# A change to a kernel

A Trainium2 kernel in raw Bass. Each change is traced through the code before it is run; then its result is given, and at the end why.

## The inputs

From the reference program:

~~~python
D_MODEL = 1024
BATCH = 1
SEQ = 256
DEPTH = 2
DEC_BATCH = 8
DEC_SEQ = 1
PAST_LEN = 1024
PAGE_SIZE = 128
HEAD_DIM = 64
MOBA_HEADS = 8
NSA_HEADS = 8
NSA_KV_HEADS = 2
NSA_GROUP = NSA_HEADS // NSA_KV_HEADS
ATTN_HEADS = MOBA_HEADS + NSA_HEADS
MOBA_BLOCK = 256
MOBA_TOPK = 3
CMP_BLOCK = 32
CMP_HIDDEN = 2 * HEAD_DIM
SEL_BLOCK = 64
SEL_TOPK = 16
WINDOW = 512
WIN_QBLOCK = 128
Q_CHUNK = 16
NUM_BUCKETS = 32
MAX_DISTANCE = 128
S5_GROUP_CH = 16
S5_GROUPS = D_MODEL // S5_GROUP_CH
S5_STATE = 64
DT_MIN = 0.001
DT_MAX = 0.1
D_FF = 4 * D_MODEL
N_ATTN_LAYERS = (DEPTH + 1) // 2
N_SSM_LAYERS = DEPTH // 2
MOBA_W = MOBA_HEADS * HEAD_DIM
NSA_Q_W = NSA_HEADS * HEAD_DIM
NSA_KV_W = NSA_KV_HEADS * HEAD_DIM
IN_COLS = 3 * MOBA_W + NSA_Q_W + 6 * NSA_KV_W + 3 * NSA_HEADS
SCALE = HEAD_DIM ** -0.5
EPS = 1e-6
kernel_name = "moba_nsa_s5_hybrid_step"
~~~

The reference program's inputs, by name, type and shape:

~~~text
x_prompt: float32 [1, 256, 1024]
x_sample: float32 [8, 1, 1024]
cache_moba_kv: float32 [1, 80, 128, 2, 8, 64]
cache_nsa_kv: float32 [1, 80, 128, 4, 2, 64]
state_nsa_win: float32 [1, 8, 512, 2, 2, 64]
state_s5: float32 [1, 8, 2, 64, 64]
page_table: int32 [8, 8]
c_prompt: float32 [1, 1024]
c_sample: float32 [8, 1024]
rel_bias: float32 [32, 16]
attn_norm_g: float32 [1, 1024]
attn_ada_w: float32 [1, 1024, 3072]
attn_ada_b: float32 [1, 3072]
attn_w_in: float32 [1, 1024, 2840]
attn_qk_g: float32 [1, 6, 64]
nsa_cmp_pos: float32 [1, 2, 32, 64]
nsa_cmp_w1: float32 [1, 2, 2048, 128]
nsa_cmp_w2: float32 [1, 2, 128, 64]
attn_w_out: float32 [1, 1024, 1024]
ssm_norm_g: float32 [1, 1024]
ssm_ada_w: float32 [1, 1024, 3072]
ssm_ada_b: float32 [1, 3072]
s5_a_re: float32 [1, 64, 64]
s5_a_im: float32 [1, 64, 64]
s5_log_dt: float32 [1, 64]
s5_b_re: float32 [1, 64, 64, 16]
s5_b_im: float32 [1, 64, 64, 16]
s5_c_re: float32 [1, 64, 16, 64]
s5_c_im: float32 [1, 64, 16, 64]
s5_d: float32 [1, 1024]
s5_w_glu: float32 [1, 1024, 2048]
mlp_norm_g: float32 [2, 1024]
mlp_ada_w: float32 [2, 1024, 3072]
mlp_ada_b: float32 [2, 3072]
mlp_w1: float32 [2, 1024, 4096]
mlp_w2: float32 [2, 4096, 1024]
~~~

## The kernel

This version passes the check below. Parts that the changes do not touch are left out, as marked.

~~~python
from contextlib import ExitStack
import concourse.bass as bass
from concourse import mybir
F32 = mybir.dt.float32
I32 = mybir.dt.int32
ALU = mybir.AluOpType
ACT = mybir.ActivationFunctionType
AX = mybir.AxisListType.X
DS = bass.DynSlice
P = 128
D = 1024
KC = D // P
TP, TS = 256, 8
T = TP + TS
PAST, PAGE = 1024, 128
PAGES = PAST // PAGE
# ... lines 17 to 20 left out
MQ, MK, MV, NQ, KCMP, VCMP, KSEL, VSEL, KWIN, VWIN, GATE = 0, 512, 1024, 1536, 2048, 2176, 2304, 2432, 2560, 2688, 2816
# ... lines 22 to 33 left out
C_ID, C_MB, C_G, C_DM, C_AM, C_NI, C_MC, C_OM, C_GT, C_JM, C_SL, C_ALL = 0, 128, 130, 138, 146, 150, 154, 162, 226, 290, 294, 303
TWO_PI_A, TWO_PI_B, TWO_PI_C = 6.28125, 0.0019350051879882812, 3.019916050561733e-07
ROUND = 12582912.0
def at(ap, *dims):
    return bass.AP(tensor=ap.tensor, offset=ap.offset, ap=[list(ap.ap[0])] + [list(d) for d in dims])
# ... lines 39 to 44 stand in the diff
def panel_full(seq):
    return 16 * (seq // SLOTS + 1)
def mlp_full(n):
# ... lines 48 to 50 left out
KVS = 8
KV_CMP, KV_MK, KV_MV, KV_SK, KV_WK, KV_SV, KV_WV, KV_END = 0, 32, 96, 160, 176, 184, 200, 208
def kv_full_value(seq):
    total = 0
    for n in range(seq % KVS, seq + 1, KVS):
        total += 32 if n < KV_MK else 64 if KV_SK <= n < KV_WK or KV_SV <= n < KV_WV else 16
    return total
class Signals:
    def __init__(self, sem):
# ... lines 60 to 67 left out
        self.small_tr = sem("small_tr")
# ... lines 69 to 82 left out
        self.mods_ready = sem("mods_ready")
# ... lines 84 to 110 left out
        self.mx_tr = sem("mx_tr")
# ... lines 112 to 115 left out
        self.p_ready = sem("p_ready")
        self.l_done = sem("l_done")
        self.pv_done = sem("pv_done")
        self.osum_ready = sem("osum_ready")
# ... lines 120 to 124 left out
        self.cp_ready = sem("cp_ready")
# ... lines 126 to 139 left out
        self.dve_step = sem("dve_step")
# ... lines 141 to 175 left out
        self.win_log = sem("win_log")
        self.bias_nsa = sem("bias_nsa")
# ... lines 178 to 187 left out
def program(nc, I, O):
    scratch = nc.dram_tensor("toeplitz_rows", [16, 384], F32).ap()
    with ExitStack() as ctx:
# ... lines 191 to 198 left out
        ones = sb("ones", [P, P])
        cst = sb("cst", [P, C_ALL])
# ... lines 201 to 208 left out
        def take(n, rows=P):
            a = arena[0:rows, used[0]:used[0] + n]
            used[0] += n
            return a
        z = take(2 * IN_COLS).rearrange("p (t c) -> p t c", t=2)
        zs = take(IN_COLS, TS)
        kv = take(KVS * 512).rearrange("p (s c) -> p s c", s=KVS)
        pbuf = take(2304)
        qb = take(8 * 512).rearrange("p (b c) -> p b c", b=8)
        bias = take(8 * 256).rearrange("p (h k) -> p h k", h=8)
        kvc = take(512)
        qkT = take(2048)
        qkg = take(384).rearrange("p (i d) -> p i d", i=6)
        spt = take(1536)
# ... lines 223 to 229 stand in the diff
        nmin, lrow, wrow = take(8), take(8), take(8)
        ssc, cw, m16, l16, s4 = take(8), take(16), take(16), take(16), take(256, 8)
        pcT = take(512, 8)
        dm, gt, s32 = take(8), take(8), take(32)
# ... lines 234 to 242 left out
        sqf = sq[:, :, :].rearrange("p k t -> p (k t)")
# ... lines 244 to 250 left out
        hs32 = pbuf[:, 2048:2304].rearrange("p (k b) -> p k b", k=KC)
        pairs = arena[:, 0:8192]
# ... lines 253 to 259 stand in the diff
        actT = take(32 * T).rearrange("p (f t) -> p f t", f=32)
        BT = take(LAG * 2048).rearrange("p (e r k n) -> p e r k n", e=4, r=2, k=8)
        cosT = take(NT * STEPS).rearrange("p (e k t) -> p e k t", e=4, k=8)
        sinT = take(NT * STEPS).rearrange("p (e k t) -> p e k t", e=4, k=8)
# ... lines 264 to 287 left out
        X = arena[:, 0:NT * 2 * (STEPS + 1)].rearrange("p (q r t) -> p q r t", q=NT, r=2)
# ... lines 289 to 293 left out
        psum = ctx.enter_context(nc.psum_tensor("psum", [P, 8, 512], F32))
        bank = [psum[:, i, :] for i in range(8)]
        N = Signals(sem)
        ring_full = [sem(f"ring_full{i}") for i in range(SLOTS)]
        mlp_full_at = [sem(f"mlp_full{i}") for i in range(SLOTS)]
        kv_full = [sem(f"kv_full{i}") for i in range(KVS)]
        kv_free = [sem(f"kv_free{i}") for i in range(KVS)]
        block = ctx.enter_context(nc.Block())
        def pages_at(first, n):
            _, values = nc.values_load_multi_w_load_instructions(pt[0:1, DS(first, n)], [mybir.EngineType.SP], min_val=0, max_val=POOL - 1)
            return [DS(v, 1) for v in values]
        toeplitz = [bass.AP(tensor=scratch.tensor, offset=h0_ * 384, ap=[[1, P], [384, 8], [1, 256]]) for h0_ in (0, 8)]
        @block.sync
        def _(sp):
            sp.dma_start(pt[:], I["page_table"].rearrange("b (o p) -> o (b p)", o=1)).then_inc(N.c_loaded, 16)
            sp.dma_start(crow[0:1, :], I["c_prompt"]).then_inc(N.c_loaded, 16)
            sp.dma_start(crow[1:9, :], I["c_sample"]).then_inc(N.c_loaded, 16)
            sp.dma_start(cst[:], I["c_cst"]).then_inc(N.c_loaded, 16)
            for t in range(2):
                sp.dma_start(xrow[t], I["x_prompt"][0, t * P:(t + 1) * P, :]).then_inc(N.x_loaded, 16)
            sp.dma_start(xrow[2], I["x_sample"].rearrange("b t d -> (b t) d")).then_inc(N.x_loaded, 16)
# ... lines 315 to 329 left out
            for dst, src in small:
                sp.dma_start(dst, src).then_inc(N.small_loaded, 16)
            sp.wait_ge(N.c_loaded, 64)
            moba = I["cache_moba_kv"][0].rearrange("n p a h d -> n p (a h d)")
            nsa = I["cache_nsa_kv"][0].rearrange("n p a h d -> n p (a h d)")
            def moba_units(first, col, runs):
                with sp.Fori(0, TS) as r:
                    found = runs(r)
                    for j in range(KVS):
# ... lines 339 to 360 stand in the diff
                        found = pages_at(r * 16 + u * 2, 8)
                    sp.wait_ge(kv_free[u], r + 1)
                    for g in range(2):
                        sp.dma_start(kv[:, u, 256 * g:256 * g + 256], nsa[found[2 * (u % 4) + g], :, 0:256].rearrange("n p c -> (n p) c")
                                     ).then_inc(kv_full[u], 16)
            cmp_units(0)
            cmp_units(1)
            sp.wait_ge(N.bias_ev, 1)
            sp.dma_start(scratch, tz).then_inc(N.tz_stored, 16)
            sp.wait_ge(N.tz_stored, 16)
# ... lines 371 to 385 stand in the diff
                (s5row[:, 0, :], I["s5_a_re"][0].rearrange("(q j) n -> q (j n)", j=2)),
                (s5row[:, 1, :], I["s5_a_im"][0].rearrange("(q j) n -> q (j n)", j=2)),
# ... lines 388 to 397 left out
            for n, (dst, src) in enumerate(loads):
                sp.dma_start(dst, src).then_inc(N.s5_rows_loaded if n < 4 else N.s5_loaded, 16)
            sp.dma_start(O["win_sample"][0, :, 0:511].rearrange("b t a k d -> b (t a k d)"),
                         I["state_nsa_win"][0, :, 1:512].rearrange("b t a k d -> b (t a k d)")).then_inc(N.y_stored, 16)
            sp.wait_ge(N.fin_ev, 2)
            sp.dma_start(O["s5_prompt"][0, 0].rearrange("r (q j) n -> (r q) (j n)", j=2), finrow[0:64, 0, :]).then_inc(N.y_stored, 16)
            sp.dma_start(O["s5_sample"][0].rearrange("(a b) r (q j) n -> (b r q) a (j n)", b=2, j=2), finrow[:, 1:5, :]).then_inc(N.y_stored, 16)
            for t in range(3):
                sp.wait_ge(N.y_out_ev, 2 * (t + 1))
                dst = O["y_prompt"][0, t * P:(t + 1) * P, :] if t < 2 else O["y_sample"].rearrange("b t d -> (b t) d")
                sp.dma_start(dst, yrow[0:P if t < 2 else TS, t, :]).then_inc(N.y_stored, 16)
            sp.wait_ge(N.y_stored, 16 * 6)
        @block.gpsimd
        def _(pool):
            nc.gpsimd.memset(ones[:], 1.0).then_inc(N.ones_made, 1)
# ... lines 413 to 478 left out
        def pairs_of(n, e, h):
            return at(pairs[64 * e:64 * e + 64, 2048 * h + 8 * (n % (2 * KVS)):], (4096, 2), (P, 16), (1, 8))
# ... lines 481 to 492 stand in the diff
            return late1[:, i % 2]
        GROUPS = ((0, 16, 0), (NQ, 8, 16), (KSEL, 2, 24), (KWIN, 2, 26))
# ... lines 495 to 499 left out
        def _(pe):
# ... lines 501 to 507 left out
            def x_turn():
                pe.wait_ge(N.x_loaded, 48)
                for k in range(KC):
                    if k >= 2:
                        pe.wait_ge(N.x_ev, k - 1)
                    for t in range(3):
                        rows = P if t < 2 else TS
                        last = tr(bank[2 + k % 2][:, P * t:P * t + rows], xrow[t][:, P * k:P * k + P], rows)
                    last.then_inc(N.x_tr, 1)
            def small_turn():
# ... lines 518 to 520 left out
                tr(bank[6][:, 136:168], posrow, 32).then_inc(N.small_tr, 1)
# ... lines 522 to 556 left out
            def squares_part(n, k):
                cols = TP if n else T
# ... lines 559 to 561 left out
                if k == KC - 1:
                    if n:
                        pe.wait_ge(N.x_ready, n)
                        for g in range(4):
                            rows = slice(32 * g, 32 * g + 32)
# ... lines 567 to 681 left out
            mm(bank[0][:, 0:512], ones[:], s_raw, start=True, stop=True).then_inc(N.gate_sum, 1)
# ... lines 683 to 691 left out
            pe.wait_ge(N.cmp_ev, 4 * KVS + 1)
# ... lines 693 to 705 left out
            own_m, own_s, own_w = own[:, 0:64], own[:, 64:128], own[:, 128:192]
            def sums_max(br, last_dim, mine):
                pe.wait_ge(N.mx_in, br + 1)
                out = max_of(br)
                last = tr(out[0:64, 0:P], last_dim)
                if mine is not None:
                    last = tr(out[0:64, P:P + 8], mine, 8)
                last.then_inc(N.mx_tr, 1)
            def sums_spread(br):
                pe.wait_ge(N.mx_diag, br + 1)
                mm(spread_of(br), ones[0:64, :], diag, start=True, stop=True).then_inc(N.mx_bc, 1)
# ... lines 717 to 732 stand in the diff
            sums(0, own_m)
            def p_of(half, b4, pg):
                return pbuf[:, 1024 * half + 256 * b4 + 32 * pg:1024 * half + 256 * b4 + 32 * pg + 32]
            def moba_pv(r):
                for j in range(KVS):
                    seq, half, pg = KV_MV + KVS * r + j, j % 2, 4 * (r % 2) + j // 2
                    rows = slice(64 * half + 32 * (pg % 2), 64 * half + 32 * (pg % 2) + 32)
                    pe.wait_ge(kv_full[seq % KVS], kv_full_value(seq))
                    mm(bank[5][rows, 0:512], p_of(half, r // 2, pg), kv[:, seq % KVS, :],
                       start=(r == 0 and pg < 2), stop=(r == 7 and pg == 7)).then_inc(kv_free[seq % KVS], 1)
# ... lines 743 to 745 left out
            pe.wait_ge(N.mods_ready, 2)
# ... lines 747 to 778 left out
            def pair_rest(i):
# ... lines 780 to 791 left out
                if i >= 4:
# ... lines 793 to 798 left out
                    rows = slice(64 * (h % 2), 64 * (h % 2) + 64)
# ... lines 800 to 803 left out
                for pr in range(2):
                    if i < 4:
                        rows, v = slice(64 * pr, 64 * pr + 64), MV + 64 * (2 * i + pr)
                        first, final = True, True
                    else:
                        v = (VSEL, VWIN)[pr] + 64 * (h // 4)
                        first, final = False, pr == 1
# ... lines 811 to 814 left out
            def pair_step(i, first, end):
                if i < end:
                    pair_scores(i)
                if i > first:
                    pair_rest(i - 1)
            pe.wait_ge(N.qk_ev, 4)
            pe.wait_ge(N.kc_copied, 1)
            pe.wait_ge(N.mods_ready, 3)
# ... lines 823 to 831 left out
            last.then_inc(N.pv_done, 1)
            def turn_keys(n):
                seq = KV_SK + n
                pe.wait_ge(kv_full[seq % KVS], kv_full_value(seq))
                if n >= 2:
                    pe.wait_ge(N.keys_ev, n - 1)
                for x in range(4):
                    last = tr(bank[2 + n % 2][:, P * x:P * x + P], kv[:, seq % KVS, P * x:P * x + P])
                    if x == 0 and n:
                        last.then_inc(kv_free[(seq - 1) % KVS], 1)
                last.then_inc(N.keys_tr, 1)
            def score_keys(n):
                pe.wait_ge(N.keys_ev, n + 1)
                for x in range(4):
                    i = 4 * n + x
                    b, out = (i // 8, bank[6][:, 8 * i:8 * i + 8]) if n < 16 else (n - 16, bank[1][:, 8 * i - 256:8 * i - 248])
                    for g in range(4):
                        rows = slice(32 * g, 32 * g + 32)
                        last = mm(out[rows, :], keysT[:, n % 2, P * x + 32 * g:P * x + 32 * g + 32], qT[:, b, :], start=True, stop=True)
                        if n == 23 and x == g == 0:
                            last.then_inc(kv_free[(KV_SK + n) % KVS], 1)
                last.then_inc(N.keys_mm, 1)
            pe.wait_ge(N.zs_normed, 1)
            for h in range(NSA_H):
                last = mm(bank[0][64 * (h // GRP):64 * (h // GRP) + 64, 8 * h:8 * h + 8], zs[:, NQ + HD * h:NQ + HD * h + HD],
# ... lines 857 to 863 stand in the diff
                    pe.wait_ge(N.osum_ready, 1)
                    for c in range(4):
                        last = mm(bank[0][:, 8 * c:8 * c + 8], omoba[:, P * c:P * c + P], gt, start=True, stop=True)
# ... lines 867 to 878 left out
                elif n == 7:
                    pe.wait_ge(N.kcp_ev, 1)
                    sums_max(1, s_cs, None)
                elif n == 8:
                    sums_spread(1)
# ... lines 884 to 891 stand in the diff
                    ada(3, bank[0:1], bank[7], first=i, end=i + 1)
                if n == 19:
                    sums_max(2, m1, own_s)
# ... lines 895 to 910 left out
            pe.wait_ge(N.win_log, 1)
            pe.wait_ge(N.ada_row, 6 * 4)
            for h in range(NSA_H):
                r = slice(64 * (h % 2), 64 * (h % 2) + 64)
                for t in range(2):
                    last = mm(bank[h % 2][:, (t * 4 + h // 2) * 8:(t * 4 + h // 2) * 8 + 8],
# ... lines 917 to 952 stand in the diff
            for i in range(2):
                seq = SEQ["w_out"] + i
# ... lines 955 to 1069 left out
            def states_in(half):
                pe.wait_ge(N.u_ready, 1 + 2 * half)
                for kk in range(4):
                    for e in range(4):
                        for r in range(2):
                            c = TP * r + STEPS * kk
                            for g in range(4):
                                rows = slice(32 * g, 32 * g + 32)
# ... lines 1078 to 1082 left out
            def y_of(k):
                out = y_bank(k)
                for d in range(LAG - 1):
                    for e in range(4):
                        rows = slice(32 * e, 32 * e + 32)
# ... lines 1088 to 1104 left out
            for k in range(KC):
                for r in range(2):
                    for e in range(4):
                        c = 64 * k + 32 * r + 8 * e
                        for g in range(4):
                            rows = slice(32 * g, 32 * g + 32)
# ... lines 1111 to 1150 left out
            for t in range(3):
                rows = P if t < 2 else TS
# ... lines 1153 to 1157 left out
        def _(act):
            step = [0]
            def then(ins):
                step[0] += 1
                ins.then_inc(N.act_step, 1)
                act.wait_ge(N.act_step, step[0])
# ... lines 1164 to 1235 left out
            for p in range(6):
# ... lines 1237 to 1239 left out
                for t in range(2):
                    act.wait_ge(N.mm_done, 4 * W_IN_SEQ[p] + (4 if t else 1))
                    nc.scalar.copy(z[:, t, 512 * p:512 * p + w], bank[3 * (p % 2) + t][:, 0:w]).then_inc(N.z_ev, 1)
                    if t == 0:
                        act.wait_ge(N.zs_sum, p + 1)
                        nc.scalar.copy(zs[:, 512 * p:512 * p + w], bank[3 * (p % 2) + 2][0:TS, 0:w]).then_inc(N.z_ev, 1)
# ... lines 1246 to 1255 left out
            act.wait_ge(N.cmp_tr, 4 * KVS + 1)
# ... lines 1257 to 1263 left out
            last.then_inc(N.gelu_ev, 1)
            def turn_evac(n0):
# ... lines 1266 to 1275 stand in the diff
            ada_evac(2, bank[2:4])
            act.wait_ge(N.head_sums, 3)
# ... lines 1278 to 1283 left out
            def pair_exp(i):
                act.wait_ge(N.pr_log, i + 1)
                buf = sps[i % 2]
# ... lines 1287 to 1306 left out
            def pair_steps(first, end):
                for i in range(first, end + 1):
                    if i > first:
                        pair_evac(i - 1)
                    if i < end:
                        pair_exp(i)
                    if i > first:
                        pair_out(i - 1)
# ... lines 1315 to 1319 left out
            for kh in range(KVH):
                rows = slice(64 * kh, 64 * kh + 64)
# ... lines 1322 to 1324 left out
            f(gates_s, zs[:, GATE:GATE + 24], ACT.Sigmoid).then_inc(N.gates_ready, 1)
# ... lines 1326 to 1328 left out
            act.dma_start(bias, toeplitz[1]).then_inc(N.bias_nsa, 16)
# ... lines 1330 to 1347 left out
            f(s_cs, s_cs, ACT.Exp).then_inc(N.p_exp, 1)
# ... lines 1349 to 1356 left out
            act.wait_ge(N.cp_log, 1)
            f(s_cp, s_cp, ACT.Exp).then_inc(N.cp_exp, 1)
# ... lines 1359 to 1366 stand in the diff
                        between(m // 2)
                    act.wait_ge(N.mm_done, mlp_done(0) + 8 * seg + m + 1)
                    f(actT[:, 8 * seg + m, :], bank[m % 4][:, 0:T], ACT.Relu).then_inc(N.relu_ev, 1)
# ... lines 1370 to 1441 left out
            for t in range(3):
                rows = P if t < 2 else TS
# ... lines 1444 to 1448 left out
        def _(dve):
            step = [0]
            def then(ins):
                step[0] += 1
                ins.then_inc(N.dve_step, 1)
                dve.wait_ge(N.dve_step, step[0])
            tt, ts = nc.vector.tensor_tensor, nc.vector.tensor_scalar
            stt, red, cp = nc.vector.scalar_tensor_tensor, nc.vector.tensor_reduce, nc.vector.tensor_copy
            rcp = nc.vector.reciprocal
            def mods_evac(n):
                dve.wait_ge(N.ada_tr, 6 * (n + 1))
                src = bank[6 if n == 2 else 7]
# ... lines 1461 to 1493 left out
            def add_out(n, src, k, gate, t8):
                stt(out=xT[:, k, 0:TP], in0=src[:, 0:TP], scalar=gate[:, 0:1],
                    in1=xT[:, k, 0:TP], op0=ALU.mult, op1=ALU.add)
                tt(t8, src[:, TP:T], gate[:, 1:9], ALU.mult).then_inc(N.out_free, 1)
            def add_samples(n, count):
# ... lines 1499 to 1502 left out
                else:
                    then(tt(xs, xs, tmp8x, ALU.add))
                    then(tt(tmp8x, xs, xs, ALU.mult))
                    red(ss8, at(cT[:, 0, 0:], (1, 8), (32, 8)), AX, ALU.add).then_inc(N.x_ready, 1)
# ... lines 1507 to 1509 left out
            for u in range(KVS):
                dve.sem_inc(kv_free[u], 1)
# ... lines 1512 to 1515 left out
            dve.wait_ge(N.small_tr, 1)
# ... lines 1517 to 1522 left out
            cp(biasC, bank[5][:, 128:136])
            cp(biasO, bank[5][0:8, 136:152])
# ... lines 1525 to 1530 stand in the diff
            for half in range(2):
                cp(dm[64 * half:64 * half + 64, :], cst[0:64, C_DM:C_DM + 8])
                for par in range(2):
                    rows = slice(64 * half + 32 * par, 64 * half + 32 * par + 32)
# ... lines 1535 to 1551 left out
            def head_norms(zv, ssv, groups, room, tiles, n):
                first = groups[0][2]
# ... lines 1554 to 1564 left out
                ts(part, part, 1.0 / HD, EPS, ALU.mult, ALU.add).then_inc(N.head_sums, 1)
                dve.wait_ge(N.head_roots, n)
                then(rcp(part, part))
            def scaled(zs_or_z, ssv, groups, gains, tiles):
                rows = TS if tiles == 1 else P
# ... lines 1570 to 1591 left out
            ts(sss[:, 0:8], sss[:, 0:8], 1.0 / HD, EPS, ALU.mult, ALU.add).then_inc(N.head_sums, 1)
# ... lines 1593 to 1607 left out
            with dve.Fori(0, TS) as b:
                for pg in range(PAGES):
                    dve.wait_ge(kv_full[pg], b * 16 + kv_full_value(KV_MK + pg))
                    if pg % 2 == 0:
                        dve.wait_ge(N.scored, b * 4 + pg // 2 + 1)
                    tt(prod[:, 512 * (pg % 2):512 * (pg % 2) + 512], kv[:, pg, :], qb[:, DS(b, 1), :].rearrange("p b c -> p (b c)"),
                       ALU.mult).then_inc(kv_free[pg], 1)
                    if pg % 2:
                        dve.wait_ge(kv_free[pg], b + KV_MK // KVS + 2)
# ... lines 1617 to 1621 left out
            cp(m1[:, 0:1], s_raw[:, 0:1]).then_inc(N.moba_scored, 1)
# ... lines 1623 to 1633 left out
            then(tt(w4.rearrange("p (b n h) -> p b n h", b=8, n=4), e4.rearrange("p (b n h) -> p b n h", b=8, n=4), nidx, ALU.mult))
            then(red(m1, at(w4, (32, 8), (1, 8), (8, 4)), AX, ALU.max))
            then(tt(e4.rearrange("p (b n h) -> p b n h", b=8, n=4), at(m1, (8, 8), (0, 4), (1, 8)), nidx, ALU.is_equal))
# ... lines 1637 to 1643 stand in the diff
                then(red(mx, max_of(br)[0:64, 0:P + (8 if mine is not None else 0)], AX, ALU.max))
                ts(diag, ident[0:64, 0:64], mx[:, 0:1], None, ALU.mult).then_inc(N.mx_diag, 1)
                dve.wait_ge(N.mx_bc, br + 1)
                if tiles:
                    v = at(src, (8 * tiles, 8), (8, tiles), (1, 8))
                    tt(v, v, at(spread_of(br), (8, 8), (0, tiles), (1, 8)), ALU.subtract)
                    tt(mine, mine, spread_of(br)[0:8, :], ALU.subtract).then_inc(N.log_ready, 1)
                else:
# ... lines 1652 to 1660 stand in the diff
            soft(0, s_log, 8, own[:, 0:64])
            mods_evac(1)
            dve.wait_ge(N.z_ev, 18)
# ... lines 1664 to 1667 left out
            cp(kvc, bank[7][:, 0:512]).then_inc(N.kc_copied, 1)
# ... lines 1669 to 1682 left out
            def pair_log(i):
# ... lines 1684 to 1686 left out
                buf = sps[i % 2].rearrange("p (a c) -> p a c", a=2)
                head, per_row = (2 * i, 256) if i < 4 else (i - 4, 0)
# ... lines 1689 to 1693 left out
                red(at(nm[:, 1:], (2, 2)), buf[:, :, P:384], AX, ALU.min).then_inc(N.pr_log, 1)
            def pair_scale(i):
# ... lines 1696 to 1699 left out
                    then(tt(w.rearrange("p (a t) -> p a t", a=2), w.rearrange("p (a t) -> p a t", a=2),
                            at(gates[:, 3 * (i - 4) + 1:], (1, 2), (24, 2)), ALU.mult))
# ... lines 1702 to 1709 stand in the diff
                        pair_log(i)
            dve.wait_ge(N.bias_back, 16)
            dve.wait_ge(N.z_stored, 16)
            pair_steps(0, 4)
# ... lines 1714 to 1720 stand in the diff
                    then(tt(rec, rec, gcol[:, br - 1:br], ALU.mult))
            def turned(n):
                dve.wait_ge(N.osum_mm, n + 1)
                cp(hT[:, 4 * n:4 * n + 4, TP:T], bank[0][:, 0:32].rearrange("p (c b) -> p c b", c=4)).then_inc(N.oTs_ready, 1)
            weights(0)
# ... lines 1726 to 1733 stand in the diff
            then(tt(sqf[0:8, 256:384], kvp[:, 0:P], kvp[:, 0:P], ALU.mult))
            red(ssc[:, 0:4], sqf[:, 0:256].rearrange("p (h d) -> p h d", d=64), AX, ALU.add)
            then(red(ssc[0:8, 4:6], sqf[0:8, 256:384].rearrange("p (h d) -> p h d", d=64), AX, ALU.add))
            ts(ssc[:, 0:4], ssc[:, 0:4], 1.0 / HD, EPS, ALU.mult, ALU.add)
            ts(ssc[0:8, 4:6], ssc[0:8, 4:6], 1.0 / HD, EPS, ALU.mult, ALU.add).then_inc(N.kc_ss, 1)
# ... lines 1739 to 1758 left out
            then(tt(s_cs.rearrange("p (a b h) -> p a b h", a=2, b=4), at(cw, (8, 2), (0, 4), (1, 8)),
                    at(cst[:, C_AM:], (0, 2), (1, 4), (0, 8)), ALU.add))
            ts(m1[:, 0:1], m1[:, 0:1], 0.0, None, ALU.mult).then_inc(N.mx_in, 1)
# ... lines 1762 to 1778 stand in the diff
            for src, c0 in enumerate((KSEL, KWIN)):
                for t in range(2):
                    last = cp(zdup[:, t, src].rearrange("p h (r d) -> p h r d", r=2), at(z[:, t, c0:], (64, 2), (0, 2), (1, 64)))
            last.then_inc(N.zdup_ready, 1)
            dve.wait_ge(N.keys_mm, 16)
            then(logits(s_log, bank[6][:, 0:512], 8, 0, 1))
# ... lines 1785 to 1790 stand in the diff
            s3 = s_cp.rearrange("p (i n) -> p i n", n=8)
            then(red(m16, s3, AX, ALU.max))
            then(ts(m16, m16, -1e20, None, ALU.max))
# ... lines 1794 to 1796 left out
            then(ts(l16, l16, 1e-30, None, ALU.max))
            then(rcp(l16, l16))
            then(tt(l16.rearrange("p (a t h) -> p a t h", a=2, t=2), l16.rearrange("p (a t h) -> p a t h", a=2, t=2),
# ... lines 1800 to 1809 stand in the diff
                dve.wait_ge(N.mm_done, mm_value)
                add_out(n, src, k, mods[:, n, 16 + k], tmp8x[:, k, :])
# ... lines 1812 to 1821 left out
            def mlp_out(n, layer, it):
                for m in range(4):
                    dve.wait_ge(N.mm_done, it * 16 + mlp_done(PANEL["w2_%d" % layer]) + 8 * (m // 2) + 7 + m % 2)
                    src, k = psum[:, m, :], DS(it * 4 + m, 1)
# ... lines 1826 to 1844 left out
            ts(sv(7), sv(7), 3.1415925, -3.1415925, ALU.min, ALU.max).then_inc(N.s5_ang, 1)
# ... lines 1846 to 1920 left out
            for r in range(2):
                for hb in range(2):
                    src = bank[4 + 2 * r + hb][:, 0:512].rearrange("p (a c) -> p a c", c=16)
# ... lines 1924 to 1930 left out
            for m in range(1, LAG):
                for half in range(2):
                    tiles = slice(16 * half, 16 * half + 16)
# ... lines 1934 to 2016 left out
            def states_out(half, e, turned):
                p1, p2 = t12[:, e % 2, 0], t12[:, e % 2, 1]
                x = X[:, 16 * half:16 * half + 16].rearrange("p (k e) r t -> p k e r t", e=4)[:, :, e, :, 1:STEPS + 1]
                tiles = lambda ap: ap.rearrange("p (k t) -> p k t", k=4)
# ... lines 2021 to 2032 left out
            def y_evac(k):
                dve.wait_ge(N.y_mm, 2 * (k // 2) + 2)
                by_token = lambda ap: at(ap, (1, STEPS), (STEPS, LAG))
                src = bank[(1, 2, 4, 5)[k // 2]][:, TP * (k % 2):]
# ... lines 2037 to 2095 left out
    ], axis=1)
# ... lines 2097 to 2110 left out
def kernel(**inputs):
# ... lines 2112 to 2117 left out
    ins = {n[3:]: nc.dram_tensor(n, a.shape, mybir.dt.from_np(a.dtype), kind="ExternalInput").ap() for n, a in arrays.items()}
# ... lines 2119 to 2122 left out
~~~

## The check

Each version is built for the chip and then run in the instruction-level simulator with its race detector on. The run must end, and the outputs must be finite and agree with the reference within bounds. A version can fail by a data race, a semaphore race, a deadlock, NaN or inf, wrong values, a read of memory that it has not written, or a refusal by the build. The simulator fills memory that was never written with NaN and refuses most reads of bytes that still belong to an earlier tile. The race detector takes semaphore waits and drains, with what follows from them, as order. Queue order serves between TensorE's matmuls and transposes, except in the row-tile case below; on another engine it does not order a compute instruction's write after an earlier compute instruction's read, whatever the distance. It also counts as data races, when nothing orders them, two engines on one PSUM bank and 32-partition quadrant, reads included; two matmuls from different row tiles of one tiling mode into one bank and quadrant; and two Pool instructions in which different Q7 cores both read or both write the same 16 partitions, the cores being counted from each operand's start partition. A wait on an engine's compute instruction covers its earlier compute instructions. Most reads of SBUF or PSUM bytes last written under another tensor's name are refused, padding included.

## Change 1, to the kernel above

~~~diff
--- before.py
+++ after.py
@@ -39,6 +39,7 @@
 SLOTS = 4
 SEQ = dict(ada0=0, cmp=6, cmp_p=20, ada2=22, ada3=28, w_out=34)
 W_IN_SEQ, ADA1_SEQ = (8, 9, 11, 13, 15, 17), (10, 12, 14, 16, 18, 19)
+W_ORDER = (0, 4, 1, 5, 2, 6, 3, 7)
 ADA3_AT = (11, 13, 15, 17, 19, 21)
 MLP_START = 36
 PANEL = dict(w1_0=0, w2_0=16, glu=32, w1_1=40, w2_1=56)
@@ -223,7 +224,7 @@
         biasP, biasC, biasO, biasCP = take(128), take(8), take(16, 8), take(128)
         s_win, own = take(256), take(192, 8)
         m1, mx, diag, lsum, lrec = take(64), take(1, 64), take(64, 64), take(64), take(1)
-        gcol, gtmp = take(3, 64), take(24, 64)
+        gcol, gtmp, zero32 = take(3), take(24), take(32)
         ss, sss, gates, gates_s = take(56), take(28, 8), take(48), take(24, 8)
         posT, pbias, w2c = take(32), take(2), take(128)
         kvp, kpd, kcTp, s_cs, s_cp = take(256, 8), take(256, 8), take(16), take(64), take(128)
@@ -253,7 +254,8 @@
         p_pairs = kvc
         sp_, pT = spt[:, 0:768], spt[:, 768:1536]
         sps, pTs = (sp_, z[:, 0, 0:768]), (pT, z[:, 1, 0:768])
-        otmp, oacc, obr = z[0:64, 1, 768:896], z[0:64, 0, MV:MV + 512], z[0:64, 1, MV:MV + 512]
+        otmp, oacc, obr = z[:, 1, 768:896], z[:, 0, MV:MV + 512], z[:, 1, MV:MV + 512]
+        wbuf = sqf[:, 0:2048]
         omoba = z[:, 0, MV:MV + 512]
         zdup = spt[:, 0:1024].rearrange("p (t s h c) -> p t s h c", t=2, s=2, h=2)
         used[0] = 0
@@ -339,22 +341,22 @@
                         sp.wait_ge(kv_free[j], r + first // KVS + 1)
                         sp.dma_start(kv[:, j, :], moba[found[j], :, col:col + 512].rearrange("n p c -> (n p) c")
                                      ).then_inc(kv_full[j], 16)
-            def nsa_units(first, col):
+            def nsa_units(first, col, runs):
                 with sp.Fori(0, 2) as r:
                     for u in range(KVS):
                         if u % 2 == 0:
-                            found = pages_at(r * 32 + u * 4, 8)
+                            found = runs(r, u)
                         sp.wait_ge(kv_free[u], r + first // KVS + 1)
                         for g in range(4):
                             sp.dma_start(kv[:, u, g * P:(g + 1) * P],
                                          nsa[found[4 * (u % 2) + g], :, col:col + P].rearrange("n p c -> (n p) c")
                                          ).then_inc(kv_full[u], 16)
-            def window_units(first, which):
-                for b in range(TS):
-                    sp.wait_ge(kv_free[b], first // KVS + 1)
-                    sp.dma_start(kv[:, b, :].rearrange("p (t c) -> p t c", t=4),
+            def window_units(first, which, order):
+                for n, b in enumerate(order):
+                    sp.wait_ge(kv_free[n], first // KVS + 1)
+                    sp.dma_start(kv[:, n, :].rearrange("p (t c) -> p t c", t=4),
                                  I["state_nsa_win"][0, b, :, which].rearrange("(t p) k d -> p t (k d)", p=P)
-                                 ).then_inc(kv_full[b], 16)
+                                 ).then_inc(kv_full[n], 16)
             def cmp_units(r):
                 for u in range(KVS):
                     if u % 4 == 0:
@@ -371,15 +373,15 @@
             sp.dma_start(bias, toeplitz[0]).then_inc(N.bias_back, 16)
             cmp_units(2)
             cmp_units(3)
-            def in_turn(r):
-                low, high = (pages_at(r * 4 + first, 4) for first in (0, 4 * PAGES))
+            def in_turn(at_page):
+                low, high = (pages_at(at_page + first, 4) for first in (0, 4 * PAGES))
                 return [p for pair in zip(low, high) for p in pair]
             moba_units(KV_MK, 0, lambda r: pages_at(r * 8, 8))
-            moba_units(KV_MV, 512, in_turn)
-            nsa_units(KV_SK, 256)
-            window_units(KV_WK, 0)
-            nsa_units(KV_SV, 384)
-            window_units(KV_WV, 1)
+            moba_units(KV_MV, 512, lambda r: in_turn(r * 4))
+            nsa_units(KV_SK, 256, lambda r, u: pages_at(r * 32 + u * 4, 8))
+            window_units(KV_WK, 0, range(TS))
+            nsa_units(KV_SV, 384, lambda r, u: in_turn(r * 16 + 2 * u))
+            window_units(KV_WV, 1, W_ORDER)
             sp.wait_ge(N.x_ready, 1)
             sp.wait_ge(N.z_stored, 16 * 6)
             loads = [
@@ -481,12 +483,12 @@
         def turned_of(n, e, h):
             return at(bank[2 + n % 2][64 * h:64 * h + 64, e:], (256, 2), (2, 16), (32, 8))
         def max_of(br):
-            return bank[4][:, 128:264] if br in (1, 2) else bank[2][:, 0:136]
+            return bank[4][:, 128:264] if br else bank[2][:, 0:136]
         def spread_of(br):
-            return bank[4][:, 320:384] if br in (1, 2) else bank[3][:, 0:64]
+            return bank[4][:, 320:384] if br else bank[3][:, 0:64]
         def l_of(br):
-            c = 0 if br else 400
-            return bank[4][0:64 if br else P, c:c + 1]
+            c = (400, 0, 0, 1)[br]
+            return bank[4][:, c:c + 1]
         def ada_row(i):
             return hT[:, 4 + 2 * (i % 2):6 + 2 * (i % 2), 0:TP]
         def late_row(i):
@@ -717,16 +719,12 @@
             def sums(br, mine):
                 pe.wait_ge(N.p_ready, br + 1)
                 l = l_of(br)
-                if br == 0:
-                    for half in range(2):
-                        for par in range(2):
-                            rows, cols = slice(64 * half + 32 * par, 64 * half + 32 * par + 32), slice(32 * half, 32 * half + 32)
-                            mm(l[rows, :], lsum[:, cols], ones[:, 0:1], start=True, stop=False)
+                for half in range(2):
+                    for par in range(2):
+                        rows, cols = slice(64 * half + 32 * par, 64 * half + 32 * par + 32), slice(32 * half, 32 * half + 32)
+                        last = mm(l[rows, :], (s_cs if br == 1 else lsum)[:, cols], ones[:, 0:1], start=True, stop=mine is None)
+                        if mine is not None:
                             last = mm(l[rows, :], mine[:, cols], ones[0:8, 0:1], start=False, stop=True)
-                else:
-                    last = mm(l, s_cs if br == 1 else lsum, ones[:, 0:1], start=True, stop=mine is None)
-                    if mine is not None:
-                        last = mm(l, mine, ones[0:8, 0:1], start=False, stop=True)
                 last.then_inc(N.l_done, 1)
             sums_max(0, m1, own_m)
             sums_spread(0)
@@ -857,7 +855,11 @@
                           ident[0:TS, 0:TS], start=True, stop=True)
             last.then_inc(N.q_bc, 1)
             pe.wait_ge(N.gates_ready, 1)
-            mm(bank[1][0:64, 0:24], cst[0:8, C_GT:C_GT + 64], gates_s, start=True, stop=True).then_inc(N.small_tr, 1)
+            for half in range(2):
+                for par in range(2):
+                    rows = slice(64 * half + 32 * par, 64 * half + 32 * par + 32)
+                    last = mm(bank[1][rows, 0:24], cst[0:8, C_GT + 32 * half:C_GT + 32 * half + 32], gates_s, start=True, stop=True)
+            last.then_inc(N.small_tr, 1)
             def beside_keys(n):
                 if n == 1:
                     pe.wait_ge(N.q_bc_ev, 9)
@@ -884,8 +886,10 @@
                 elif n == 10:
                     sums(1, None)
                     for half in range(2):
-                        last = mm(bank[5][32 * half:32 * half + 32, 0:P], s_cs[:, 32 * half:32 * half + 32],
-                                  kvc[:, 256 + P * half:256 + P * half + P], start=True, stop=True)
+                        for par in range(2):
+                            rows = slice(64 * half + 32 * par, 64 * half + 32 * par + 32)
+                            last = mm(bank[5][rows, 0:P], zero32 if par else s_cs[:, 32 * half:32 * half + 32],
+                                      kvc[:, 256 + P * half:256 + P * half + P], start=True, stop=True)
                     last.then_inc(N.pv_done, 1)
                 if n in ADA3_AT:
                     i = ADA3_AT.index(n)
@@ -917,36 +921,49 @@
                               qkT[r, TP * (h // 2) + P * t:TP * (h // 2) + P * t + P], kcTp[r, 8 * (h // 4):8 * (h // 4) + 8],
                               start=True, stop=True)
             last.then_inc(N.cp_mm, 1)
-            def pages_pv(br, mine, vcol, units, tiles):
-                if br == 3:
-                    sums_max(br, m1, mine)
-                    sums_spread(br)
-                sums(br, mine)
-                for u in range(units[1] - units[0]):
-                    seq = units[0] + u
-                    pe.wait_ge(kv_full[seq % KVS], kv_full_value(seq))
-                    for g in range(4):
-                        b, pg = divmod(4 * u + g, tiles)
-                        last = mm(bank[5][32 * (b // 4):32 * (b // 4) + 32, 0:P], p_of(b // 4, b % 4, pg),
-                                  kv[:, seq % KVS, P * g:P * g + P], start=(b % 4 == 0 and pg == 0), stop=False)
-                    last.then_inc(kv_free[seq % KVS], 1)
-                    if br == 2 and u % 2:
-                        if u == 1:
-                            pe.wait_ge(N.cp_ready, 1)
-                            pe.wait_ge(N.mods_ready, 4)
-                            pe.wait_ge(N.bias_nsa, 16)
-                        pair_step(4 + u // 2, 4, 12)
-                if br == 2:
-                    pair_step(12, 4, 12)
+            def page_pv(buf, b, pg, v, c, first, final):
+                half, par = b // 4, pg % 2
+                at_col = 1024 * half + 256 * (b % 4) + 32 * pg
+                return mm(bank[5][64 * half + 32 * par:64 * half + 32 * par + 32, c:c + P], buf[:, at_col:at_col + 32], v,
+                          start=first, stop=final)
+            def own_pv(mine, vcol, c):
                 for half in range(2):
-                    last = mm(bank[5][32 * half:32 * half + 32, 0:P], mine[:, 32 * half:32 * half + 32],
+                    last = mm(bank[5][64 * half:64 * half + 32, c:c + P], mine[:, 32 * half:32 * half + 32],
                               zs[:, vcol:vcol + P], start=False, stop=True)
                 last.then_inc(N.pv_done, 1)
-            pages_pv(2, own_s, VSEL, (KV_SV, KV_WV), 8)
-            pages_pv(3, own_w, VWIN, (KV_WV, KV_END), 4)
+            pe.wait_ge(N.pv_done, 2)
             pe.wait_ge(N.osum_ready, 2)
+            sums_max(3, m1, own_w)
+            sums(2, own_s)
+            for u in range(16):
+                seq = KV_SV + u
+                pe.wait_ge(kv_full[seq % KVS], kv_full_value(seq))
+                for g in range(4):
+                    b, pg = u // 4 + 4 * (g % 2), 2 * (u % 4) + g // 2
+                    last = page_pv(pbuf, b, pg, kv[:, seq % KVS, P * g:P * g + P], 0, u == 0, u == 15 and pg % 2 == 1)
+                last.then_inc(kv_free[seq % KVS], 1)
+                if u == 0:
+                    sums_spread(3)
+                elif u == 15:
+                    own_pv(own_s, VSEL, 0)
+                if u % 2:
+                    if u == 1:
+                        sums(3, own_w)
+                        pe.wait_ge(N.cp_ready, 1)
+                        pe.wait_ge(N.mods_ready, 4)
+                        pe.wait_ge(N.bias_nsa, 16)
+                    pair_step(4 + u // 2, 4, 12)
+            for u in range(0, 8, 2):
+                for n in (u, u + 1):
+                    pe.wait_ge(kv_full[(KV_WV + n) % KVS], kv_full_value(KV_WV + n))
+                for t in range(4):
+                    for n in (u, u + 1):
+                        last = page_pv(wbuf, W_ORDER[n], t, kv[:, (KV_WV + n) % KVS, P * t:P * t + P], P, u == 0 and t < 2, u == 6 and t == 3)
+            own_pv(own_w, VWIN, P)
+            pair_step(12, 4, 12)
+            pe.wait_ge(N.osum_ready, 3)
             for c in range(4):
-                last = mm(bank[0][:, 8 * c:8 * c + 8], oacc[:, P * c:P * c + P], cst[0:64, C_G:C_G + 8], start=True, stop=True)
+                last = mm(bank[0][:, 8 * c:8 * c + 8], oacc[:, P * c:P * c + P], gt, start=True, stop=True)
             last.then_inc(N.osum_mm, 1)
             pe.wait_ge(N.pr_oev, 8)
             pe.wait_ge(N.oTs_ready, 2)
@@ -1266,10 +1283,10 @@
                 for g in range(4):
                     act.wait_ge(N.qk_tr, n0 + g + 1)
                     nc.scalar.copy(qkT[:, 512 * g:512 * g + 512], bank[2 + g % 2][:, 0:512]).then_inc(N.qk_ev, 1)
-            def exp_pages(br, src, tiles, mine):
+            def exp_pages(br, src, tiles, mine, buf=pbuf):
                 act.wait_ge(N.log_ready, br + 1)
                 for half in range(2):
-                    f(at(pbuf[:, 1024 * half:], (264, 4), (32, tiles), (1, 8)),
+                    f(at(buf[:, 1024 * half:], (264, 4), (32, tiles), (1, 8)),
                       at(src[:, 32 * tiles * half:], (8 * tiles, 4), (8, tiles), (1, 8)), ACT.Exp)
                 f(mine, mine, ACT.Exp).then_inc(N.p_exp, 1)
             exp_pages(0, s_log, 8, own[:, 0:64])
@@ -1359,8 +1376,8 @@
             act.wait_ge(N.z_normed, 2)
             act.dma_start(O["nsa_prompt"].rearrange("(t p) c -> p t c", p=P), z[:, :, KCMP:KCMP + 512]).then_inc(N.z_stored, 16)
             act.dma_start(O["win_prompt"].rearrange("(t p) c -> p t c", p=P), z[:, :, KWIN:KWIN + 256]).then_inc(N.z_stored, 16)
+            exp_pages(3, s_win, 4, own[:, 128:192], wbuf)
             pair_steps(4, 12)
-            exp_pages(3, s_win, 4, own[:, 128:192])
             def relu_first(seg, between=lambda e: None):
                 for m in range(8):
                     if m % 2 == 0:
@@ -1525,6 +1542,7 @@
             for par in range(2):
                 last = cp(at(biasCP[:, 64 * par:], (32, 2), (8, 4), (1, 8)), at(bank[5][:, 152 + par:], (64, 2), (2, 4), (8, 8)))
             last.then_inc(N.bias_ev, 1)
+            nc.vector.memset(zero32, 0.0)
             cp(s4.rearrange("p (b i) -> p b i", b=8), at(ident[0:8, 0:8], (1, 8), (0, 32)))
             for g in range(4):
                 cp(s32[32 * g:32 * g + 32, :], ident[32 * g:32 * g + 32, 32 * g:32 * g + 32])
@@ -1637,7 +1655,7 @@
             ts(e4, e4, NEG, None, ALU.mult)
             then(logits(s_log, s_raw, 8, 0, 0))
             then(tt(at(s_log, (16, 32), (8, 2), (1, 8)), at(s_log, (16, 32), (8, 2), (1, 8)), at(e4, (8, 32), (0, 2), (1, 8)), ALU.add))
-            def soft(br, src, tiles, mine):
+            def soft(br, src, tiles, mine, buf=pbuf):
                 if tiles:
                     red(m1, at(src, (8 * tiles, 8), (1, 8), (8, tiles)), AX, ALU.max).then_inc(N.mx_in, 1)
                 dve.wait_ge(N.mx_tr, br + 1)
@@ -1652,9 +1670,11 @@
                     tt(src, src, spread_of(br), ALU.subtract).then_inc(N.log_ready, 1)
                 dve.wait_ge(N.p_exp, br + 1)
                 if tiles:
+                    if br == 3:
+                        dve.wait_ge(N.l_done, 3)
                     for half in range(2):
                         last = red(lsum[:, 32 * half:32 * half + 32].rearrange("p (b h) -> p b h", b=4),
-                                   at(pbuf[:, 1024 * half:], (264, 4), (1, 8), (32, tiles)), AX, ALU.add)
+                                   at(buf[:, 1024 * half:], (264, 4), (1, 8), (32, tiles)), AX, ALU.add)
                     last.then_inc(N.p_ready, 1)
                 else:
                     ts(m1[:, 0:1], m1[:, 0:1], 0.0, None, ALU.mult).then_inc(N.p_ready, 1)
@@ -1702,8 +1722,10 @@
                 buf = sps[i % 2].rearrange("p (a c) -> p a c", a=2)
                 tt(buf[:, :, 0:P], buf[:, :, 0:P], at(w, (2, 2), (0, P)), ALU.mult)
                 tt(buf[:, :, P:384], buf[:, :, P:384], at(w[:, 1:], (2, 2), (0, 256)), ALU.mult).then_inc(N.pr_p, 1)
-            def pair_steps(first, end):
+            def pair_steps(first, end, between=lambda: None):
                 for i in range(first, end + 1):
+                    if i == end:
+                        between()
                     if i > first:
                         pair_scale(i - 1)
                     if i < end:
@@ -1714,7 +1736,7 @@
             def weights(br):
                 dve.wait_ge(N.l_done, br + 1)
                 dve.wait_ge(N.pv_done, br + 1)
-                rec = lrec[0:64 if br else P]
+                rec = lrec
                 then(ts(rec, l_of(br), 1e-30, None, ALU.max))
                 then(rcp(rec, rec))
                 if br:
@@ -1726,8 +1748,8 @@
             stt(out=omoba.rearrange("p (h d) -> p h d", d=64), in0=bank[5][:, 0:512].rearrange("p (h d) -> p h d", d=64),
                 scalar=lrec[:, 0:1], in1=at(dm, (1, 8), (0, 64)), op0=ALU.mult, op1=ALU.mult).then_inc(N.osum_ready, 1)
             dve.wait_ge(N.small_tr, 2)
-            then(tt(gtmp.rearrange("p (h j) -> p h j", j=3), bank[1][0:64, 0:24].rearrange("p (h j) -> p h j", j=3),
-                    at(cst[0:64, C_DM:], (1, 8), (0, 3)), ALU.mult))
+            then(tt(gtmp.rearrange("p (h j) -> p h j", j=3), bank[1][:, 0:24].rearrange("p (h j) -> p h j", j=3),
+                    at(dm, (1, 8), (0, 3)), ALU.mult))
             red(gcol, at(gtmp, (1, 3), (3, 8)), AX, ALU.add).then_inc(N.small_ev, 1)
             turned(0)
             tt(sqf[:, 0:256], kvc[:, 0:256], kvc[:, 0:256], ALU.mult)
@@ -1762,17 +1784,19 @@
             soft(1, s_cs, 0, None)
             def nsa_out(br):
                 weights(br)
-                head = otmp[:, 0:P]
-                then(ts(head, bank[5][0:64, 0:P], lrec[0:64, 0:1], None, ALU.mult))
+                head, c = otmp[:, 0:P], P if br == 3 else 0
+                then(ts(head, bank[5][:, c:c + P], lrec[:, 0:1], None, ALU.mult))
                 o3 = (oacc if br == 1 else obr).rearrange("p (k g d) -> p k g d", k=2, g=4)
-                then(tt(o3, at(head, (64, 2), (0, 4), (1, 64)), at(cst[0:64, C_DM:], (4, 2), (1, 4), (0, 64)), ALU.mult))
+                last = tt(o3, at(head, (64, 2), (0, 4), (1, 64)), at(dm, (4, 2), (1, 4), (0, 64)), ALU.mult)
                 if br > 1:
-                    ins = tt(oacc, oacc, obr, ALU.add)
-                    if br == 3:
-                        ins.then_inc(N.osum_ready, 1)
-                    else:
-                        then(ins)
+                    then(last)
+                    last = tt(oacc, oacc, obr, ALU.add)
+                if br == 2:
+                    then(last)
+                else:
+                    last.then_inc(N.osum_ready, 1)
             nsa_out(1)
+            dve.wait_ge(N.osum_ready, 2)
             head_norms(zf, ss, GROUPS[1:], sqf, 2, 5)
             then(scaled(z_heads, ss, GROUPS[1:], GAINS[2:], 2))
             dve.sem_inc(N.z_normed, 1)
@@ -1785,6 +1809,7 @@
             soft(2, s_log, 8, own[:, 64:128])
             dve.wait_ge(N.keys_mm, 24)
             logits(s_win, bank[1][:, 256:512], 4, 4, 1).then_inc(N.win_log, 1)
+            then(nc.vector.memset(wbuf, 0.0))
             dve.wait_ge(N.cp_mm, 1)
             then(stt(out=s_cp.rearrange("p (a c) -> p a c", a=2), in0=psum[:, 0:2, 0:64], scalar=SCALE,
                      in1=biasCP.rearrange("p (a c) -> p a c", a=2), op0=ALU.mult, op1=ALU.add))
@@ -1800,10 +1825,10 @@
                     at(gates, (3, 2), (24, 2), (6, 4)), ALU.mult))
             tt(s3, s3, at(l16, (1, 16), (0, 8)), ALU.mult).then_inc(N.cp_ready, 1)
             mods_evac(3)
+            dve.wait_ge(N.win_log, 1)
+            soft(3, s_win, 4, own[:, 128:192], wbuf)
             dve.wait_ge(N.bias_nsa, 16)
-            pair_steps(4, 12)
-            nsa_out(2)
-            soft(3, s_win, 4, own[:, 128:192])
+            pair_steps(4, 12, lambda: nsa_out(2))
             nsa_out(3)
             turned(1)
             def static_out(n, k, mm_value, src):
~~~

### Trace

1. The hunks, in order.
- W_ORDER = (0,4,1,5,2,6,3,7) is new.
- gcol, gtmp grow to 128 rows; zero32 (32 columns) is new.
- otmp, oacc, obr grow to 128 rows; wbuf = sqf[:, 0:2048].
- SP: nsa_units and window_units take orders; in_turn takes a page start.
- max_of and spread_of use bank 4 for br 3; l_of columns in bank 4 are (400, 0, 0, 1).
- sums always writes four quadrants; the gate matmul into bank 1 is split over four quadrants.
- The br 1 product goes into four quadrants of bank 5, with zero32 for par = 1.
- pages_pv is replaced: br 2 uses bank 5 columns 0:128, br 3 uses 128:256, with pair_step between.
- ACT: exp_pages(3) into wbuf moves before pair_steps.
- DVE: memset of zero32 and wbuf, soft(3) before pair_steps, nsa_out(2) inside pair_steps, nsa_out at 128 rows.

2. Space and shapes. gcol, gtmp and zero32 add only tens of columns per partition at most, and oacc and obr stay inside z. sq flattened holds 8 × 264 = 2112 columns if it keeps the KC by T shape that `p k t` suggests; its declaration is left out. wbuf's last exp column is 1024 + 3*264 + 3*32 + 7 = 1919, inside 2048. Nothing to pursue.

3. Do the selected pages match their weights? For r=0, u=0 `in_turn` gives 0,32,1,33,2,34,3,35. Unit 0 holds 0,32,1,33, and PE takes b = 0,4,0,4 with pg = 0,0,1,1; eight pages per batch make page 32 batch 4. Unit 7: found at u=6 starts at 12, so g=0 is page 14, b=1, pg=6. Unit 15: r=1, u=7 uses start 16+12=28, second half 30,62,31,63; PE has b=3,7 and pg=6,7. These agree. Window slot n holds W_ORDER[n], and PE reads slot (KV_WV+n)%8 = n with the same entry. Closed.

4. Accumulation starts in bank 5. At u=0 the four g give (half,par) = (0,0),(1,0),(0,1),(1,1), one start per quadrant. The window starts are n=0,1 (b=0,4) at t=0 and t=1, again one per quadrant. They clear bits over the bank, but by the Trainium skill's PSUM page the data stay, and the br 2 group is finished by then. Values survive.

5. Who zeroes wbuf outside the diagonal? `then(nc.vector.memset(wbuf, 0.0))` completes before soft(3) increments log_ready to 4, for which exp_pages(3) waits. head_norms' earlier use of sqf as room is followed by head_sums and a wait on head_roots, so the memset is behind the reads. zero32 is set on DVE long before l_of(1); PE's later waits on DVE increments cover it.

6. Does the moved soft(3) deadlock? DVE raises mx_in to 4 after mods_evac(3); PE has issued cp_mm and waits at `sums_max(3, m1, own_w)`. PE then runs sums(2), giving l_done 3, and u=0, then sums_spread(3), which waits mx_diag 4. DVE raises that after mx_tr 4. ACT does exp_pages(3) before pair_steps, so p_exp 4 arrives; DVE waits l_done 3, already issued, then raises p_ready 4 for sums(3) at u=1. No cycle.

7. Bank 4 around that sequence. PE issues
`sums_max(3, m1, own_w)`
`sums(2, own_s)`.
The first writes bank[4][0:64, 128:264] and raises mx_tr to 4. The second waits `p_ready, br + 1` = 3, met already by soft(2), and writes `bank[4][:, 0:1]` in all four quadrants. DVE in soft(3) does `dve.wait_ge(N.mx_tr, br + 1)` and then `red(mx, max_of(br)[0:64, 0:P + 8])`, a read of bank 4, quadrants 0 and 1. Is the read ordered with sums(2)? DVE's wait covers the transposes only; its `l_done, 3` wait comes after p_exp, far behind the red. PE's next wait on soft(3) is mx_diag 4 in sums_spread(3), after sums(2) and the u=0 products. p_ready 3 comes from an earlier instruction than the red. So nothing orders them in either direction.

8. Is that access harmful although the columns differ? The Trainium skill's PSUM page says that a TensorE write and a VectorE access in one bank and quadrant collide whether or not the bytes overlap. The check counts the same pair. In the kernel before the change br 3 used banks 2 and 3 for its maxima, and sums(br) followed sums_spread(br) and p_ready of its own branch, so no such pair arose there. The hunks around lines 1643 and 1644 are contiguous, so no unseen wait stands between mx_tr and the red.

9. Bank 5 has a second place. At u=15 own_pv(own_s) raises pv_done to 3, pair_step(11) runs, and then the window loop writes bank[5][..., 128:256]. Its printed waits are kv_full only. DVE calls `between()` at i=12: nsa_out(2) waits l_done 3 and pv_done 3, then reads `bank[5][:, 0:128]`. pair_step(11) includes pair_rest(10), which could wait on pair_scale(10) at most, and that precedes between(). PE waits for osum_ready 3 only after the window products. These two are unordered as well, on all four quadrants.

10. The rest, briefly. l_of(2) read in nsa_out(2): pv_done 3 covers sums(3), issued at u=1, so that read of bank 4 is behind both sums. The lsum rewrite for br 3 waits l_done 3, so it follows sums(2). oacc at 128 rows is first written by nsa_out(1), and osum_ready 2 holds PE and DVE there. The gate split writes disjoint quadrants of bank 1 before small_tr.

11. Weighing. The earliest met is step 7: sums(2) against the maximum of branch 3 in bank 4. Missing order does not depend on timing, so a detector that follows semaphores should report it on every schedule. The bank 5 pair of step 9 is a second of the same kind, met later. No build fault, deadlock or wrong value precedes them. The forecast is a data race by a PSUM bank conflict.

Verdict before the run: it fails with a data race (chance of passing: 5 in 100).

### Result

The version failed with a data race.

~~~text
PsumBankConflict: PSUM bank conflict (core 0): DVE READ(psum) and the earlier PE WRITE(psum) both use PSUM bank 4, partitions 0-31, and nothing orders them: the earlier instruction is PE instruction #1790 and engine DVE is only synchronized with PE instructions through #1789.
Prior Instruction I-4992 :  PE Matmult wait:S[p_ready]>=3 out=[dt.float32@psum_set+2048:[[4096, 32], [1, 1]]] in=[dt.float32@sb_ones_set:[[128, 128], [1, 1]], dt.float32@sb_arena_set+26401:[[28672, 128], [1, 32]]] start_tensor_calc=True stop_tensor_calc=False tile_size=(128, 32) tile_position=(0, 0) 
Current Instruction I-9264 : DVE TensorReduce wait:S[mx_tr]>=4 out=[dt.float32@sb_arena_set+26336:[[28672, 64], [1, 1]]] in=[dt.float32@psum_set+2176:[[4096, 64], [1, 136]]] op=AluOpType.max axis=AxisListType.X  update:S[dve_step]++1
~~~

## Trying a fix

Step 7 found it: PE instruction #1790 is `sums(2, own_s)` in bank 4, the TensorReduce is the branch 3 maximum, and `mx_tr` 4 covers PE only through #1789. Issuing the sums first puts them under that wait; step 9's bank 5 pair is mended through `pv_done` 4.

~~~diff
--- before.py
+++ after.py
@@ -934,6 +934,6 @@
             pe.wait_ge(N.pv_done, 2)
             pe.wait_ge(N.osum_ready, 2)
+            sums(2, own_s)
             sums_max(3, m1, own_w)
-            sums(2, own_s)
             for u in range(16):
                 seq = KV_SV + u
@@ -1736,5 +1736,5 @@
             def weights(br):
                 dve.wait_ge(N.l_done, br + 1)
-                dve.wait_ge(N.pv_done, br + 1)
+                dve.wait_ge(N.pv_done, 4 if br == 2 else br + 1)
                 rec = lrec
                 then(ts(rec, l_of(br), 1e-30, None, ALU.max))
~~~

`mx_tr` 4 now follows `sums(2, own_s)`, whose `p_ready` 3 needs nothing from branch 3. In `nsa_out(2)`, `pv_done` 4 covers every window product; PE raises it before `pair_step(12)`, so `pair_scale(11)` is not needed and no cycle is seen. The main risk is hidden: `exp_pages(3)` no longer follows ACT's pair work, so the bank 0 output product may meet a pair evacuation if left-out lines use that bank. Passing is more likely than not. Chance of passing: 66 in 100.

The patched version failed with a data race.

~~~text
PsumBankConflict: PSUM bank conflict (core 0): PE WRITE(psum) and the earlier DVE READ(psum) both use PSUM bank 4, partitions 0-31, and nothing orders them: the earlier instruction is DVE instruction #448 and engine PE is only synchronized with DVE instructions through #447. Two engines may not access one 2048-byte PSUM bank within the same 32-partition quadrant at the same time, reads included and whether or not their bytes overlap (here partitions 0-127 on DVE and 0-7 on PE): the bank is one single-ported RAM per partition and the hardware does not arbitrate. On trn2 the NEFF runs to completion and NRT reports TRAINIUM_NC_ERROR_TYPE_PSUM_COLLISION (NRT_EXEC_COMPLETED_WITH_ERR, code 1004), a colliding read can return corrupted data and a colliding Activation or DVE write is mostly dropped; measured for every pairing of a PE write, an Activation read or write and a DVE read or write in one block, clean across quadrants and across banks. Order the two with a semaphore wait, or put them on different banks. (neuron-cc's scheduler fences such pairs, in a pass concourse does not run; Tile
~~~

### A second try, on top of the first

The first fault is gone; one that it hid now shows, and the first patch fell short there. The message, cut after "Tile", names DVE read #448 on 128 partitions of bank 4 and a later PE write on partitions 0-7. The matching DVE reads are those of `l_of(br)`, now `bank[4][:, c:c + 1]`. The eight-row write is likely a left-out transpose in `pair_rest(11)`. The change put `pair_step(12, 4, 12)` after `own_pv(own_w, VWIN, P)`, so `pv_done` 4 frees DVE before PE's last pair. `l_of(3)`, after `pair_scale(11)`, is #448; `l_of(2)` is read before it. This repair orders both: PE takes `pr_p` 12 (4 + 8 scales) before that pair, and DVE takes `pr_oev` 8 before `nsa_out(3)`.

~~~diff
--- before.py
+++ after.py
@@ -961,4 +961,5 @@
                         last = page_pv(wbuf, W_ORDER[n], t, kv[:, (KV_WV + n) % KVS, P * t:P * t + P], P, u == 0 and t < 2, u == 6 and t == 3)
             own_pv(own_w, VWIN, P)
+            pe.wait_ge(N.pr_p, 12)
             pair_step(12, 4, 12)
             pe.wait_ge(N.osum_ready, 3)
@@ -1830,4 +1831,5 @@
             dve.wait_ge(N.bias_nsa, 16)
             pair_steps(4, 12, lambda: nsa_out(2))
+            dve.wait_ge(N.pr_oev, 8)
             nsa_out(3)
             turned(1)
~~~

`pr_p` 12 comes after `nsa_out(2)`, which needs only `pv_done` 4, already raised; `pr_oev` 8, the count PE itself awaits next, likely marks ACT's last pair output. So no cycle is seen, and bank 4 passes from DVE to the last pair and back. It also puts the bank 0 product behind ACT's pair work. Left open: an earlier ACT output in bank 4, or a different meaning of that count. Passing is somewhat more likely than not. Chance of passing: 68 in 100.

The patched version passed the check.

The run confirms that the added waits and the first try's lines together close both bank 4 faults; no run tested either added wait alone, nor was the version run on a chip. It cures them, though `pr_p` 12 may be surplus: that, like the eight-row write and the meaning of `pr_oev` 8, rests on left-out lines. It gives up `nsa_out(2)` beside the window products. "The matching DVE reads are those of `l_of(br)`" is too narrow: `spread_of(br)` is also read on 128 partitions, but before `p_ready` 4, which PE awaits in `sums(3, own_w)`. "The count PE itself awaits next" is not exact: PE awaits `osum_ready` 3 before `pr_oev` 8.

## Why change 1 failed

The rule, in the check's text and on the Trainium skill's PSUM page, is that two engines' accesses to one bank and quadrant must be ordered whatever the bytes. A wait covers only what the raising engine issued up to the awaited increment, and what that engine's own waits had covered by then.

The second fault falls under the same rule. Before the change, `pages_pv(2, ...)` ran `pair_step(12, 4, 12)` before it raised `pv_done` to 3, so the DVE read of `l_of(2)` came behind every pair. Branch 3's read was later still: `exp_pages(3, ...)` stood after ACT's `pair_steps(4, 12)`. The change moved both guards: the exponentials went ahead of the pairs, and the last pair went behind both products. The count then no longer spoke for that pair. The read that met it is that of `l_of(3)`.

A run on a chip could go wrong too (not run): that page measured a TensorE write overlapping a VectorE read as `PSUM_COLLISION` with wrong reads.

The trace in hindsight. Step 7 decided it, with step 8 supplying the bank and quadrant rule. Recounted: 1024 + 3*264 + 3*32 + 7 = 1919; unit 7 takes pages 14, 46, 15, 47; unit 15 takes 30, 62, 31, 63; pair_step at u=15 is 4 + 7 = 11.

Step 2 rested on the unprinted shape of sq, step 5 on the unprinted body of head_norms, step 9 on that of pair_rest.

The bank 5 pair of step 9 was not reported by the later runs, since the first try already ordered it: in the patched version `nsa_out(2)` waits for `pv_done` 4, raised after the window products. Step 10 ordered the read of `l_of(2)` behind both sums but did not ask what the pairs still to come write in bank 4, and it did not follow the read of `l_of(3)`; the second fault lay there. On step 6, the first result settles only that the run reached soft(3); the last run shows that the patched version ends without a deadlock.

To carry over. When a change moves a result to another PSUM bank, or moves work past the count that stood for it, list every access to that bank and quadrant by any two engines, reads included, and check that semaphore waits, with or without a drain, order each pair even where the columns differ.
